# A change to a kernel

A Trainium2 kernel in raw Bass. Each change is traced through the code before it is run; then its result is given, and at the end why.

## The inputs

From the reference program:

~~~python
D_MODEL = 1024
BATCH = 1
SEQ = 256
DEPTH = 2
HEAD_DIM = 64
BRANCH_WIDTH = 256
N_HEADS_A = 4
IDX_HEADS = 4
IDX_DIM = 32
TOPK_MAX = 256
N_GROUPS_B = 4
GROUP_DIM_B = 64
CHUNK = 128
N_HEADS_C = 4
CONV_WIDTH = 3
Q_BLOCK = 128
ROPE_THETA = 10000.0
N_BRANCH = 4
N_EXPERT_GROUPS = 4
EXPERTS_PER_GROUP = 8
N_EXPERTS = N_EXPERT_GROUPS * EXPERTS_PER_GROUP
TOPK_IN_GROUP = 2
D_EXPERT = 256
MOE_BLOCK = 128
EPS = 1e-6
SPLIT_SIZES = (BRANCH_WIDTH, BRANCH_WIDTH, BRANCH_WIDTH,
               IDX_HEADS * IDX_DIM, IDX_DIM, IDX_HEADS,
               BRANCH_WIDTH, BRANCH_WIDTH,
               BRANCH_WIDTH, BRANCH_WIDTH, BRANCH_WIDTH,
               BRANCH_WIDTH, BRANCH_WIDTH, BRANCH_WIDTH,
               N_BRANCH * D_MODEL)
W_IN_COLS = sum(SPLIT_SIZES)
kernel_name = 'hybrid_gated_mixer_hmoe'
_drawn_inputs = setup_inputs
def setup_inputs(seed: int = 0) -> dict:
    key = jax.random.key(seed)
    ks = jax.random.split(key, 19)
    def nrm(k, shape, fan):
        return jax.random.normal(k, shape, jnp.float32) * fan ** -0.5
    def noise(k, shape, s):
        return jax.random.normal(k, shape, jnp.float32) * s
    return {
        'x': jax.random.normal(ks[0], (BATCH, SEQ, D_MODEL), jnp.float32),
        'positions': jnp.broadcast_to(jnp.arange(SEQ, dtype=jnp.int32), (BATCH, SEQ)),
        'norm1_g': 1.0 + noise(ks[1], (DEPTH, D_MODEL), 0.02),
        'w_in': nrm(ks[2], (DEPTH, D_MODEL, W_IN_COLS), D_MODEL),
        'sgu_ln_g': 1.0 + noise(ks[3], (DEPTH, BRANCH_WIDTH), 0.02),
        'sgu_ln_b': noise(ks[4], (DEPTH, BRANCH_WIDTH), 0.02),
        'w_spatial': nrm(ks[5], (DEPTH, N_GROUPS_B, CHUNK, CHUNK), CHUNK),
        'b_spatial': 1.0 + noise(ks[6], (DEPTH, N_GROUPS_B, CHUNK), 0.1),
        'conv_w': nrm(ks[7], (DEPTH, CONV_WIDTH, BRANCH_WIDTH), CONV_WIDTH),
        'w_branch': nrm(ks[8], (DEPTH, N_BRANCH, BRANCH_WIDTH, D_MODEL), BRANCH_WIDTH),
        'w_out': nrm(ks[9], (DEPTH, D_MODEL, D_MODEL), D_MODEL),
        'norm2_g': 1.0 + noise(ks[10], (DEPTH, D_MODEL), 0.02),
        'w_router_group': nrm(ks[11], (DEPTH, D_MODEL, N_EXPERT_GROUPS), D_MODEL),
        'b_router_group': noise(ks[12], (DEPTH, N_EXPERT_GROUPS), 0.01),
        'w_router_expert': nrm(ks[13], (DEPTH, D_MODEL, N_EXPERTS), D_MODEL),
        'b_router_expert': noise(ks[14], (DEPTH, N_EXPERTS), 0.01),
        'w_exp_gate': nrm(ks[15], (DEPTH, N_EXPERTS, D_MODEL, D_EXPERT), D_MODEL),
        'w_exp_up': nrm(ks[16], (DEPTH, N_EXPERTS, D_MODEL, D_EXPERT), D_MODEL),
        'w_exp_down': nrm(ks[17], (DEPTH, N_EXPERTS, D_EXPERT, D_MODEL), D_EXPERT),
        'norm_f_g': 1.0 + noise(ks[18], (D_MODEL,), 0.02),
    }
def setup_inputs(seed=0):
    import zlib
    import numpy as np
    out = dict(_drawn_inputs(seed))
    spreads = {}
    factors = {'sgu_ln_g': 3.628, 'sgu_ln_b': 3.573, 'b_router_group': 4.051, 'norm_f_g': 2.908}
    for name, (base, spread) in spreads.items():
        noise = np.random.default_rng([zlib.crc32(name.encode()), seed]).standard_normal(out[name].shape)
        drawn = base * np.exp(spread * noise) if base else spread * noise
        out[name] = __import__('jax').numpy.asarray(drawn.astype(out[name].dtype))
    for name, factor in factors.items():
        out[name] = (out[name] * factor).astype(out[name].dtype)
    return out
~~~

## The kernel

This version passes the check below. Parts that the changes do not touch are left out, as marked.

~~~python
import math
from contextlib import ExitStack
import numpy as np
import concourse.bass as bass
from concourse import mybir
F32 = mybir.dt.float32
F32R = mybir.dt.float32r
I32 = mybir.dt.int32
ACT = mybir.ActivationFunctionType
ALU = mybir.AluOpType
AX = mybir.AxisListType
D = 1024
T = 256
DEPTH = 2
P = 128
TT = T // P
C = D // P
# ... lines 18 to 22 left out
NE, NG, EG = 32, 4, 8
# ... lines 24 to 26 left out
ATT_SCALE = HD ** -0.5
# ... lines 28 to 37 left out
MIXER_UNITS = [("in", b[0], b[1], h)
# ... lines 39 to 43 left out
NU = len(MIXER_UNITS)
# ... lines 45 to 47 left out
MRING = 9
UNIT = 2048
HALF = UNIT // 2
SPLITS = 4
GE = 4
GROUPS = NE // GE
SLOTS = 32
MAXPASS = T // SLOTS
OFFSET = (0, 2)
# ... lines 57 to 62 stand in the diff
                ("d", 3), ("d", 4), ("d", 5), ("d", 6)))
NEXT_LOADS = [("gu", RP + k) for k in range(3)]
for _e in range(RD, NE):
    if _e + 2 < NE:
        NEXT_LOADS.append(("gu", _e + 2))
    NEXT_LOADS.append(("d", _e))
# ... lines 69 to 75 stand in the diff
    la_mm=2, la_max=2, la_exp=2, gate_prod=8, gate_sum=6, mid_mm=1, wide_mm=4, x_mid=2,
# ... lines 77 to 79 left out
    gu_mm=NE, silu_out=NE, hid_out=NE, hid_T=NE, hidT_out=NE, down_mm=NE, y_act=NE, y_dve=NE,
    scat_mm=4 * GROUPS, x_add=4 * GROUPS)
def build(nc, x_in, positions, norm1_g, w_in, sgu_ln_g, sgu_ln_b, w_spatial, b_spatial, conv_w, w_branch,
          w_out, norm2_g, w_rg, b_rg, w_re, b_re, w_eg, w_eu, w_ed, norm_f_g, out):
    ctx = ExitStack()
    with ctx:
# ... lines 86 to 90 left out
        LATE = 12 * UNIT
        ring = sb("ring", [P, LATE])
# ... lines 93 to 96 left out
        hT_hi = over("hT_hi", [P, C, T], LATE + 4 * UNIT)
        hT_lo = over("hT_lo", [P, C, T], LATE + 5 * UNIT)
        yT_hi = over("yT_hi", [P, 2, 2, T], LATE + 6 * UNIT)
        yT_lo = over("yT_lo", [P, 2, 2, T], LATE + 6 * UNIT + HALF)
        hT = late[:, 4 * UNIT:5 * UNIT].rearrange("p (c t) -> p c t", c=C)
        x = sb("x", [P, TT, D])
        wide = sb("wide", [P, TT, D])
# ... lines 104 to 106 left out
        br = sb("br", [P, 2, TT, 512])
# ... lines 108 to 115 left out
        ident = sb("ident", [P, P])
# ... lines 117 to 129 left out
        scal = sb("scal", [P, 64])
        g_rows = sb("g_rows", [2 * DEPTH * C, P])
        gT = sb("gT", [P, 2 * DEPTH * C])
# ... lines 133 to 157 left out
        hG = [b_.rearrange("p (c s) -> p c s", c=C) for b_ in
              (qkr[:, :, :].rearrange("p a n -> p (a n)"), yy[:, :, :, :].rearrange("p a t n -> p (a t n)"))]
        y_slots = [tmpP[:, :, :].rearrange("p a n -> p (a n)"), vl[:, :, :, :].rearrange("p a t n -> p (a t n)")]
        brf = br[:, :, :, :].rearrange("p a b n -> p (a b n)")
        scatT = brf[:, 256:512].rearrange("p (t s) -> p t s", t=TT)
        hid = brf[0:SLOTS, 512:1024].rearrange("p (a f) -> p a f", a=2)
# ... lines 164 to 170 left out
        ps = ctx.enter_context(nc.psum_tensor("ps", [P, 8, 512], F32))
        def sem(name):
            return ctx.enter_context(nc.semaphore(name))
        st_loaded = [sem(f"st_loaded{i}") for i in range(MRING)]
        gu_loaded = [sem(f"gu_loaded{i}") for i in range(RP)]
        d_loaded = [sem(f"d_loaded{i}") for i in range(RD)]
        x_loaded1 = sem("x_loaded1")
# ... lines 178 to 188 stand in the diff
            sem("xT_mm"), sem("xT_hi"), sem("xT_lo"), sem("first"), sem("ws_T"))
        ws_ready, block_out, rot_i, rot_a, idx_T = (
            sem("ws_ready"), sem("block_out"), sem("rot_i"), sem("rot_a"), sem("idx_T"))
# ... lines 192 to 203 left out
        mid_mm, x_mid, route_mm, gmax = sem("mid_mm"), sem("x_mid"), sem("route_mm"), sem("gmax")
# ... lines 205 to 208 left out
        pick_ok, wpick_ok, gath_mm, gath_out = (
            sem("pick_ok"), sem("wpick_ok"), sem("gath_mm"), sem("gath_out"))
        scat_T, scatT_out, gu_mm, silu_out = (
            sem("scat_T"), sem("scatT_out"), sem("gu_mm"), sem("silu_out"))
        hid_out, hid_T, hidT_out, down_mm = (
            sem("hid_out"), sem("hid_T"), sem("hidT_out"), sem("down_mm"))
        y_act, y_dve, scat_mm, x_add = sem("y_act"), sem("y_dve"), sem("scat_mm"), sem("x_add")
        x_slot, x_diff, x_pick, x_wpick, x_gath, x_hG = (
            sem("x_slot"), sem("x_diff"), sem("x_pick"), sem("x_wpick"), sem("x_gath"), sem("x_hG"))
        x_wT, x_scatT, x_load, x_gu, x_silu, x_hid = (
            sem("x_wT"), sem("x_scatT"), sem("x_load"), sem("x_gu"), sem("x_silu"), sem("x_hid"))
        x_end = sem("x_end")
        x_hT, x_hidT, x_dn, x_y, x_sc, x_sum = (
            sem("x_hT"), sem("x_hidT"), sem("x_dn"), sem("x_y"), sem("x_sc"), sem("x_sum"))
        def layer_count(layer):
            return lambda s_, v: (s_, PER_LAYER[s_.name] * layer + v)
# ... lines 225 to 260 left out
        AT = {"att": MRING * UNIT}
        AT.update({s_: s_ * UNIT for s_ in range(MRING)})
        LATE_AT = {"split": 0, "lo0": 2 * UNIT, "lo1": 3 * UNIT, "hT0": 4 * UNIT, "hT1": 5 * UNIT, "yT": 6 * UNIT}
        def pair_slot(e, l):
            name = PAIRS[l][e % RP]
            if name in LATE_AT:
                return late[:, LATE_AT[name]:LATE_AT[name] + 2 * UNIT]
            return ring[:, AT[name]:AT[name] + 2 * UNIT]
# ... lines 269 to 286 left out
        x_pair, x_down = ring[:, MRING * UNIT:(MRING + 2) * UNIT], ring[:, (MRING + 2) * UNIT:]
        inv_freq = (ROPE_THETA ** (-np.arange(0, HD, 2) / HD)).astype(np.float32)
        SMALL_LOADS = 3 + 3 * DEPTH
# ... lines 290 to 295 stand in the diff
        lmax, lneg, lsum, linv = (scal[:, 24 + 4 * i:28 + 4 * i] for i in range(4))
# ... lines 297 to 299 left out
        def square_of_x(t):
            nc.scalar.activation(wide[:, t, :], x[:, t, :], ACT.Square, accum_out=ss[:, t:t + 1]).then_inc(squares, 1)
        def preload_sqrt():
            nc.scalar.activation(spare, eps_t[:], ACT.Sqrt)
# ... lines 304 to 317 left out
        def g1_col(l, c):
            return gT[:, C * l + c:C * l + c + 1]
        def g2_col(l, c):
            return gT[:, C * (DEPTH + l) + c:C * (DEPTH + l) + c + 1]
        def keep_warm(k, bank_no):
            for _ in range(k):
                nc.tensor.matmul(ps[:, bank_no, 0:P], ones[:], ident[:], start=True, stop=True,
                                 skip_group_check=True)
        xp = [x[:, t, :].rearrange("p (q c) -> p c q", c=C) for t in range(TT)]
        xnp = [wide[:, t, :].rearrange("p (c q) -> p c q", c=C) for t in range(TT)]
        def bank(b, n=1):
            return ps[:, b, :] if n == 1 else ps[:, b:b + n, :]
        with nc.Block() as whole:
# ... lines 331 to 338 stand in the diff
                    L = layer_count(l)
# ... lines 340 to 344 left out
                    def three(dst, st, mv, start, stop):
                        mm(dst, st[0], mv[0], start=start, stop=False, skip_group_check=True)
                        mm(dst, st[0], mv[1], start=False, stop=False, skip_group_check=True)
                        return mm(dst, st[1], mv[0], start=False, stop=stop, skip_group_check=True)
# ... lines 349 to 354 left out
                    def emptied(k):
                        pe.wait_ge(*L(block_out, k + 1))
                        if k in (2, 3, 4):
                            pe.wait_ge(*L(tr_out, k - 1))
                    def in_half(v, use, layout):
                        b0 = 2 * (use % 2)
# ... lines 361 to 368 stand in the diff
                            emptied(use - 2)
# ... lines 370 to 379 left out
                        else:
# ... lines 381 to 383 left out
                            for m in range(2):
# ... lines 385 to 394 stand in the diff
                        in_half(2 * u + 1, use, layout)
                    def wide_unit(u, use, st, first_, last_):
                        for v in (2 * u, 2 * u + 1):
                            pe.wait_ge(*L(lo_done, v + 1))
# ... lines 399 to 402 left out
                            for n, (hf, t) in enumerate(order):
# ... lines 404 to 408 left out
                                    ins.then_inc(mid_mm, 1)
# ... lines 410 to 423 stand in the diff
                            for r in range(2):
# ... lines 425 to 446 left out
                    def y_tile(ring_at):
# ... lines 448 to 460 stand in the diff
                    in_unit(3, 1)
# ... lines 462 to 558 left out
                    def m_transposes(c0):
                        for b in range(2):
                            transposes([ps[:, 4 + c0 // 2 + b, T * k + P * t:T * k + P * t + P]
                                        for k in range(2) for t in range(TT)],
                                       [merged[:, t, P * (c0 + 2 * b + k):P * (c0 + 2 * b + k) + P]
# ... lines 564 to 570 stand in the diff
                        return lambda k, t: h_tile(2 * u + k, t)
                    wide_unit(32, 22, m_tile(0), True, False)
# ... lines 573 to 584 stand in the diff
                                                      x[:, t, P * c:P * c + P], ident[:])
                            if c % 4 == 3:
# ... lines 587 to 600 stand in the diff
                    mm(ps[:, 2, 32:96], ones[:], m0.broadcast_to([P, 2, NE]), start=False, stop=False,
# ... lines 602 to 605 left out
                    def gather(g, dst_done):
                        for b in range(2):
                            for c in range(4):
                                cc = 4 * b + c
                                for t in range(TT):
                                    ins = mm(ps[:, b, P * c:P * c + P], wide[:, t, P * cc:P * cc + P],
                                             pick[:, t, :], start=(t == 0), stop=(t == TT - 1),
# ... lines 613 to 621 stand in the diff
                        ins.then_inc(done, 1)
# ... lines 623 to 627 left out
                    def down(w, par, b, done):
                        w = w.rearrange("p (k d) -> p k d", k=2)
                        for k in range(2):
                            for q in range(4):
                                ins = mm(ps[32 * q:32 * q + 32, b, 0:256], hidT[:, par, k, :],
                                         w[:, k, 256 * q:256 * q + 256], start=(k == 0), stop=(k == 1))
                        ins.then_inc(done, 1)
                    def wpick_transposes(done):
                        for t in range(TT):
                            ins = nc.tensor.transpose(ps[:, 7, P * t:P * t + P], wpick[:, t, :], ident[:])
                        ins.then_inc(done, 1)
                    def gather_group(g):
# ... lines 640 to 654 stand in the diff
                        if e >= 2:
# ... lines 656 to 681 left out
                    for e in range(NE):
# ... lines 683 to 699 left out
                        if e == NE // 2:
                            pe.wait_ge(*L(passes_ok, 1))
# ... lines 702 to 741 stand in the diff
                for t in range(TT):
                    sp.dma_start(x[:, t, :], x_v[t]).then_inc((x_loaded, x_loaded1)[t], 16)
# ... lines 744 to 747 left out
                for l in range(DEPTH):
# ... lines 749 to 785 left out
                    def extra_pass(g):
                        n = sp.snap(extra)
                        for i in range(GE):
                            sp.wait_ge(x_dn, 4 * n + i + 1)
                            for part, src in enumerate((w_eg_v, w_eu_v)):
                                sp.dma_start(x_pair[:, part * UNIT:(part + 1) * UNIT]
                                             .rearrange("p (c f) -> p c f", c=C),
                                             src[l * NE + g * GE + i]).then_inc(x_load, 16)
                            sp.dma_start(x_down.rearrange("p (k d) -> p k d", k=2), w_ed_v[l * NE + g * GE + i])\
                                .then_inc(x_load, 16)
                        sp.reg_add(extra, extra, 1)
                    with sp.If(most > 1):
                        sp.wait_ge(*L(gu_mm, NE))
                        sp.wait_ge(*L(down_mm, NE))
                        with sp.Fori(1, most):
                            with sp.Fori(0, GROUPS) as g:
                                extra_pass(g)
# ... lines 803 to 812 stand in the diff
                act.dma_start(pos_i[:], positions[0].rearrange("(t p) -> p t", p=P),
                              allow_slow_non_contiguous=True).then_inc(pos_loaded, 16)
                for k, src in enumerate((norm1_g, norm2_g)):
                    act.dma_start(g_rows[DEPTH * C * k:DEPTH * C * (k + 1), :],
# ... lines 817 to 826 stand in the diff
                    small = small_all[:, l, :]
                    def hi(u):
                        act.wait_ge(st_loaded[stage(u, l)], 16 * (NU // MRING * l + u // MRING + 1))
# ... lines 830 to 839 left out
                    def hi_half(v, l):
                        act.wait_ge(st_loaded[stage(v // 2, l)], 16 * (NU // MRING * l + 1))
                        A(half_view(split_hi[:, v, :], v), raw_half(v, l), ACT.Copy)\
                            .then_inc(hi_done, 1)
                    def token_evac(k, dst, b0, func=ACT.Copy, n=512):
                        act.wait_ge(*L(half_used, 2 * LAST_UNIT[k] + 2))
# ... lines 846 to 858 stand in the diff
                        A(yT_hi[:, at, :, :], ps[:, b0, :], ACT.Copy).then_inc(yT_hi_out, 1)
# ... lines 860 to 876 left out
                    def softmax_exp(t, buf):
                        w = P * (t + 1)
                        act.wait_ge(*L(la_max, t + 1))
                        for s_ in range(NH):
                            ins = A(buf[:, s_, 0:w], buf[:, s_, 0:w], ACT.Exp, bias=lneg[:, s_:s_ + 1],
                                    scale=ATT_SCALE, accum_out=lsum[:, s_:s_ + 1])
# ... lines 883 to 891 stand in the diff
# ... lines 892 to 991 left out
# ... lines 992 to 998 stand in the diff
# ... lines 999 to 1003 left out
# ... lines 1004 to 1022 stand in the diff
                    A(rt[:, 0:8], rt[:, 8:16], ACT.Exp).then_inc(gexp, 1)
                    act.wait_ge(*L(emax, 1))
                    A(rt[:, 16:32], rt[:, 64:80], ACT.Exp).then_inc(eexp, 1)
# ... lines 1026 to 1051 left out
                    def extra_pass():
                        n = act.snap(extra)
                        act.wait_ge(x_wT, n + 1)
                        A(scatT, ps[:, 7, 0:2 * P], ACT.Copy).then_inc(x_scatT, 1)
                        for i in range(GE):
                            act.wait_ge(x_gu, 4 * n + i + 1)
                            A(silu[:, 0, :], ps[:, 2, 0:64], ACT.Silu).then_inc(x_silu, 1)
                            act.wait_ge(x_hT, 4 * n + i + 1)
                            A(hidT[:, 0, :, :], ps[:, 4, 0:2 * SLOTS], ACT.Copy).then_inc(x_hidT, 1)
                        act.reg_add(extra, extra, 1)
# ... lines 1062 to 1066 left out
                    with act.If(most > 1):
# ... lines 1068 to 1070 left out
                        act.wait_ge(x_sum, act.snap(extra))
                        act.sem_inc(x_end, 1)
                for t in range(TT):
# ... lines 1074 to 1079 stand in the diff
                    nc.gpsimd.memset(freq[:, i:i + 1], float(inv_freq[i]))
# ... lines 1081 to 1133 left out
                for l in range(DEPTH):
# ... lines 1135 to 1190 left out
                    for j in range(2, 7):
                        hf = j % 2
                        pool.wait_ge(*L(gate_prod, j + 1))
                        m = merged[:, :, 512 * hf:512 * hf + 512]
# ... lines 1195 to 1203 stand in the diff
                        return ap.rearrange("p (i o) -> p i o", o=1).broadcast_to([P, GE, SLOTS])
# ... lines 1205 to 1240 left out
            def _(dve):
# ... lines 1242 to 1279 left out
                for l in range(DEPTH):
# ... lines 1281 to 1285 left out
                    def lo_half(v):
                        dve.wait_ge(*L(hi_done, v + 1))
# ... lines 1288 to 1299 stand in the diff
                        dve.wait_ge(*L(half_used, 2 * LAST_UNIT[k] + 2))
                        V.tensor_tensor(dst, src.rearrange("p (m t) -> p m t", m=2),
                                        ir_bc[:].rearrange("p (o t) -> p o t", o=1).broadcast_to([P, 2, T]),
                                        ALU.mult).then_inc(tr_out, 1)
# ... lines 1304 to 1431 left out
                    def gate(j, use):
                        hf = j % 2
                        dve.wait_ge(*L(block_out, use + 1))
                        dst = merged[:, :, 512 * hf:512 * hf + 512] if j < 2 else sig[:]
# ... lines 1436 to 1450 stand in the diff
                    for t in range(TT):
# ... lines 1452 to 1540 left out
                    for t in range(TT):
                        dve.wait_ge(*(L(mid_mm, 1), L(half_used, 2 * NU))[t])
                        for hf in range(2):
                            xs = x[:, t, 512 * hf:512 * hf + 512]
                            ins = V.tensor_tensor(xs, xs, bank(2 * hf + t), ALU.add)
# ... lines 1546 to 1559 stand in the diff
                        ins = V.scalar_tensor_tensor(rl[:, t, :], ps[:, t, 0:NG + NE], ir[:, t:t + 1],
# ... lines 1561 to 1595 left out
                    def pick_group(g):
                        if g >= 1:
                            dve.wait_ge(*L(gath_mm, 2 * g))
                            dve.wait_ge(*L(wpick_ok, g))
                        V.tensor_tensor(pick.rearrange("p t (i s) -> p t i s", i=GE),
                                        rankm[:, :, GE * g:GE * g + GE].rearrange("p t (i o) -> p t i o", o=1)
                                        .broadcast_to([P, TT, GE, SLOTS]),
                                        slot_no[:].rearrange("p (o a s) -> p o a s", o=1, a=1)
                                        .broadcast_to([P, TT, GE, SLOTS]), ALU.is_equal).then_inc(pick_ok, 1)
# ... lines 1605 to 1651 left out
                    for e in range(NE):
                        g, i = e // GE, e % GE
                        if i == 0 and g + 1 < GROUPS:
# ... lines 1655 to 1660 stand in the diff
                        for q in (2, 3):
# ... lines 1662 to 1669 stand in the diff
                    add_group(GROUPS - 1, (7, 0, 1, 2))
                    def extra_pass():
# ... lines 1672 to 1691 left out
                        ins.then_inc(x_sum, 1)
                        dve.reg_add(extra, extra, 1)
                    with dve.If(most > 1):
# ... lines 1695 to 1707 stand in the diff
def kernel(**inputs):
# ... lines 1709 to 1714 left out
    for name in _INS:
        a = _np.ascontiguousarray(inputs[name])
        arrays[f"in_{name}"] = a
        args.append(nc.dram_tensor(f"in_{name}", a.shape, _mybir.dt.from_np(a.dtype), kind="ExternalInput").ap())
    args.append(nc.dram_tensor("out_0", (1, T, D), F32, kind="ExternalOutput").ap())
# ... lines 1720 to 1722 left out
~~~

## The check

Each version is built for the chip and then run in the instruction-level simulator with its race detector on. The run must end, and the outputs must be finite and agree with the reference within bounds. A version can fail by a data race, a semaphore race, a deadlock, NaN or inf, wrong values, a read of memory that it has not written, or a refusal by the build. The simulator fills memory that was never written with NaN and refuses most reads of bytes that still belong to an earlier tile.

## Change 1, to the kernel above

~~~diff
--- before.py
+++ after.py
@@ -57,6 +57,8 @@
 PAIRS = (("att", 0, 2, 4, 6, "split"), ("att", 2, 4, 6, 0, "split"))
 DOWNS = (("att", "yT", 8, "lo0", "lo1", "hT1", "hT0"), ("att", 8, "yT", "lo0", "lo1", "hT1", "hT0"))
 RP, RD = 6, 7
+XT_GROUPS = ((0,), (1, 2), (3, 4), (5, 6), (7,))
+XT_GROUP_OF = (0, 1, 1, 2, 2, 3, 3, 4)
 FIRST_LOADS = ((("gu", 0), ("d", 0), ("gu", 1), ("gu", 2), ("gu", 3), ("gu", 4), ("d", 1), ("d", 2), ("gu", 5),
                 ("d", 3), ("d", 4), ("d", 5), ("d", 6)),
                (("gu", 0), ("d", 0), ("gu", 1), ("gu", 2), ("gu", 3), ("d", 1), ("d", 2), ("gu", 4), ("gu", 5),
@@ -69,7 +71,7 @@
 PG2, PBS, PCW, PBR = 0, C, C + 4, C + 10
 NSMALL = PBR + NG + NE
 PER_LAYER = dict(
-    hi_done=2 * NU, lo_done=2 * NU, half_used=2 * NU, xn_act=1, xn_pool=1, tr_out=3, diag_ok=1, ir_mm=1, xT_mm=12, xT_hi=10, xT_lo=10,
+    hi_done=2 * NU, lo_done=2 * NU, half_used=2 * NU, xn_act=1, xn_dve=1, tr_out=3, diag_ok=1, ir_mm=1, xT_mm=13, xT_hi=10, xT_lo=12,
     first=1, ws_T=1, ws_ready=1, block_out=22, rot_i=2, rot_a=2, idx_T=1, idx_out=1, rel_mm=2, rel_out=2,
     qk_T=1, qk_out=1, zc_mm=2, zc_out=2, zabs=4, zln=2, zarg=2, zexp=2, pT_mm=4, pT_out=4, pv_mm=4, y_out=4,
     conv_y=1, ln_var=1, ln_root=1, vn_dve=1, vn_done=1, sgu_mm=1, yb_done=1, yT_mm=3, yT_hi_out=4, yT_lo_out=4,
@@ -178,11 +180,12 @@
         x_loaded, pos_loaded, g1_loaded, once_loaded = (sem("x_loaded"), sem("pos_loaded"), sem("g1_loaded"),
                                                         sem("once_loaded"))
         layer_loaded, gain_loaded = sem("layer_loaded"), sem("gain_loaded")
-        out_stored, out_ready, x_out = sem("out_stored"), sem("out_ready"), sem("x_out")
+        out_stored, x_out = sem("out_stored"), sem("x_out")
+        out_act, out_dve, gained = sem("out_act"), sem("out_dve"), sem("gained")
         tab, dve_c, pool_c = sem("tab"), sem("dve_c"), sem("pool_c")
         squares, root, inv_rms = sem("squares"), sem("root"), sem("inv_rms")
-        hi_done, lo_done, half_used, xn_act, xn_pool = (
-            sem("hi_done"), sem("lo_done"), sem("half_used"), sem("xn_act"), sem("xn_pool"))
+        hi_done, lo_done, half_used, xn_act, xn_dve = (
+            sem("hi_done"), sem("lo_done"), sem("half_used"), sem("xn_act"), sem("xn_dve"))
         tr_out, diag_ok, ir_mm, gain_mm, gain_out = (
             sem("tr_out"), sem("diag_ok"), sem("ir_mm"), sem("gain_mm"), sem("gain_out"))
         xT_mm, xT_hi, xT_lo, first, ws_T = (
@@ -290,6 +293,7 @@
         trig = tmpP[:, :, :].rearrange("p a n -> p (a n)")
         ang, red, freq, turn = trig[:, 0:64], trig[:, 64:128], trig[:, 128:160], trig[:, 160:224]
         gain = ring[:, 0:D]
+        xg = ring[:, UNIT:2 * UNIT].rearrange("p (t d) -> p t d", t=TT)
         posf = scal[:, 0:TT]
         ss, var, sd, ir, nt = (scal[:, 2 * i:2 * i + 2] for i in range(1, 6))
         top8 = scal[:, 16:24]
@@ -331,8 +335,9 @@
             @whole.tensor
             def _(pe):
                 pe.wait_ge(pool_c, 2)
-                keep_warm(24, 3)
+                keep_warm(13, 3)
                 extra = pe.alloc_register("pe_extra_passes")
+                passes = []
                 pe.reg_mov(extra, 0)
                 pe.sem_inc(x_dn, 1)
                 for l in range(DEPTH):
@@ -361,8 +366,6 @@
                         h = MIXER_UNITS[v // 2][3]
                         n = unit_cols(v // 2)
                         pe.wait_ge(*L(lo_done, v + 1))
-                        if v < 4:
-                            pe.wait_ge(*L(xT_lo, v + 1))
                         chunks = [(4 * h + 2 * (v % 2) + k, k) for k in range(2)]
                         begin, end = chunks[0][0] == 0, chunks[-1][0] == C - 1
                         if begin and use >= 2:
@@ -385,10 +388,17 @@
                                 outs.append((ps[:, b0 + 1, T * m:T * m + T],
                                              lambda c, k, m=m: w_tile(v, k, BW + P * m, P),
                                              lambda c, k: h_tile(c), m == 0))
-                        for dst, st, mv, opens in outs:
+                        if v < 4:
                             for c, k in chunks:
-                                ins = three(dst, st(c, k), mv(c, k), begin and k == 0 and opens,
-                                            end and k == 1)
+                                pe.wait_ge(*L(xT_lo, XT_GROUP_OF[c] + 1))
+                                for dst, st, mv, opens in outs:
+                                    ins = three(dst, st(c, k), mv(c, k), begin and k == 0 and opens,
+                                                end and k == 1)
+                        else:
+                            for dst, st, mv, opens in outs:
+                                for c, k in chunks:
+                                    ins = three(dst, st(c, k), mv(c, k), begin and k == 0 and opens,
+                                                end and k == 1)
                         ins.then_inc(half_used, 1)
                     def in_unit(u, use, layout="natural"):
                         in_half(2 * u, use, layout)
@@ -410,14 +420,14 @@
                                 elif first_ and last_ and v % 2 == 1 and n == 1:
                                     ins.then_inc(wide_mm, 1)
                             ins.then_inc(half_used, 1)
-                    def x_transposes(after):
-                        for t in range(TT):
-                            pe.wait_ge(*after[t])
-                            for c in range(C):
-                                ins = nc.tensor.transpose(ps[:, 4 + c // 2, T * (c % 2) + P * t:T * (c % 2) + P * t + P],
-                                                          x[:, t, P * c:P * c + P], ident[:])
-                                if t == TT - 1 and c % 2 == 1:
-                                    ins.then_inc(xT_mm, 1)
+                    def xT_at(c):
+                        at = T * ((c - 1) % 2) if c else 0
+                        return ps[:, 3 + (c + 1) // 2, at:at + T]
+                    def x_transposes(t, c0, c1):
+                        for c in range(c0, c1):
+                            ins = nc.tensor.transpose(xT_at(c)[:, P * t:P * t + P], x[:, t, P * c:P * c + P], ident[:])
+                            if t == TT - 1 and c == XT_GROUPS[XT_GROUP_OF[c]][-1]:
+                                ins.then_inc(xT_mm, 1)
                     def logits(qk, t, b0, done):
                         w = P * (t + 1)
                         for m in range(2):
@@ -448,13 +458,17 @@
                         return lambda k, t: (yT_hi[:, ring_at, k, P * t:P * t + P],
                                              yT_lo[:, ring_at, k, P * t:P * t + P])
                     if l == 0:
+                        pe.wait_ge(x_loaded, 16)
+                        x_transposes(0, 0, C)
                         pe.wait_ge(g1_loaded, 32)
                         nc.tensor.transpose(ps[:, 2, 0:2 * DEPTH * C], g_rows[:], ident[0:2 * DEPTH * C, 0:2 * DEPTH * C])\
                             .then_inc(gain_mm, 1)
-                        x_transposes([(x_loaded, 16), (x_loaded1, 16)])
+                        pe.wait_ge(x_loaded1, 16)
+                        x_transposes(1, 0, C)
                     else:
-                        last = layer_count(l - 1)
-                        x_transposes([last(x_add, 4 * GROUPS - 2), last(x_add, 4 * GROUPS)])
+                        for k in range(4):
+                            pe.wait_ge(*layer_count(l - 1)(x_add, 4 * GROUPS - 3 + k))
+                            x_transposes(k // 2, C // 2 * (k % 2), C // 2 * (k % 2) + C // 2)
                     in_unit(0, 0)
                     in_unit(1, 0)
                     in_unit(2, 1)
@@ -564,7 +578,7 @@
                                         for k in range(2) for t in range(TT)], xT_mm)
                     m_transposes(0)
                     in_unit(31, 21)
-                    pe.wait_ge(*L(xT_lo, 6))
+                    pe.wait_ge(*L(xT_lo, 7))
                     def m_tile(u):
                         if u < 2:
                             return lambda k, t: (yT_hi[:, u, k, P * t:P * t + P], yT_lo[:, u, k, P * t:P * t + P])
@@ -573,12 +587,12 @@
                     pe.wait_ge(*L(gate_sum, 6))
                     m_transposes(4)
                     wide_unit(33, 22, m_tile(1), False, False)
-                    pe.wait_ge(*L(xT_lo, 8))
+                    pe.wait_ge(*L(xT_lo, 9))
                     wide_unit(34, 22, m_tile(2), False, False)
                     wide_unit(35, 22, m_tile(3), False, True)
                     pe.wait_ge(layer_loaded, 16 * 5 * (l + 1))
+                    keep_warm(4, 7)
                     for t in range(TT):
-                        keep_warm(4, 7)
                         pe.wait_ge(*L(x_mid, t + 1))
                         for c in range(C):
                             ins = nc.tensor.transpose(ps[:, 4 + 2 * t + c // 4, P * (c % 4):P * (c % 4) + P],
@@ -587,14 +601,12 @@
                                 ins.then_inc(xT_mm, 1)
                     for t in range(TT):
                         for c in range(C):
-                            if c == 0:
-                                pe.wait_ge(*L(xT_lo, 8 + t + 1))
-                            elif c == 4:
-                                pe.wait_ge(*L(xT_hi, 8 + t + 1))
+                            if c % 4 == 0:
+                                pe.wait_ge(*(L(xT_lo, 10), L(xT_lo, 11), L(xT_lo, 12), L(xT_hi, 10))[2 * t + c // 4])
                             ins = mm(ps[:, t, 0:NG + NE], hT[:, c, P * t:P * t + P], wr[:, c, :],
                                      start=(c == 0), stop=(c == C - 1), skip_group_check=True)
                         ins.then_inc(route_mm, 1)
-                    keep_warm(13, 7)
+                    keep_warm(11, 7)
                     pe.wait_ge(*L(member_ok, 1))
                     m0, m1 = member[:, 0:1, :], member[:, 1:2, :]
                     mm(ps[:, 2, 0:64], incl_T[:], member[:], start=True, stop=False, skip_group_check=True)
@@ -613,9 +625,11 @@
                                              skip_group_check=True)
                             if dst_done is gath_mm or b == 1:
                                 ins.then_inc(dst_done, 1)
-                    def gate_up(w, hg, i, b, done):
+                    def gate_up(w, hg, i, b, done, second_half=None):
                         w = w.rearrange("p (s c f) -> p s c f", s=2, c=C)
                         for c in range(C):
+                            if c == C // 2 and second_half is not None:
+                                pe.wait_ge(*second_half)
                             for j in range(4):
                                 ins = mm(ps[32 * j:32 * j + 32, b, 0:P], hg[:, c, SLOTS * i:SLOTS * i + SLOTS],
                                          w[:, :, c, 64 * j:64 * j + 64], start=(c == 0), stop=(c == C - 1))
@@ -640,15 +654,16 @@
                         pe.wait_ge(*L(pick_ok, g + 1))
                         if g == 0:
                             pe.wait_ge(*L(xn_act, 1))
-                            pe.wait_ge(*L(xn_pool, 1))
+                            pe.wait_ge(*L(xn_dve, 1))
                         if g >= 3:
                             pe.wait_ge(*L(x_add, 4 * (g - 2)))
                         gather(g, gath_mm)
                     def gate_up_expert(e):
                         pe.wait_ge(*gu_loads(e, l))
                         if e % GE == 0:
-                            pe.wait_ge(*L(gath_out, 2 * (e // GE) + 2))
-                        gate_up(pair_slot(e, l), hG[e // GE % 2], e % GE, 2 + e % 2, gu_mm)
+                            pe.wait_ge(*L(gath_out, 2 * (e // GE) + 1))
+                        gate_up(pair_slot(e, l), hG[e // GE % 2], e % GE, 2 + e % 2, gu_mm,
+                                L(gath_out, 2 * (e // GE) + 2) if e % GE == 0 else None)
                     def down_expert(e):
                         pe.wait_ge(*d_loads(e, l))
                         pe.wait_ge(*L(hidT_out, e + 1))
@@ -702,40 +717,49 @@
                             most = pe.value_load(npass[0:1, 0:1], min_val=1, max_val=MAXPASS)
                     keep_warm(4, 1)
                     scatter_group(GROUPS - 1, (7, 0, 1, 2), False)
-                    def extra_pass():
-                        n = pe.snap(extra)
-                        pe.wait_ge(x_pick, n + 1)
-                        gather(0, x_gath)
-                        pe.wait_ge(x_wpick, n + 1)
-                        wpick_transposes(x_wT)
-                        pe.wait_ge(x_hG, n + 1)
-                        for i in range(GE):
-                            pe.wait_ge(x_load, 192 * n + 48 * (i + 1))
-                            gate_up(x_pair, hG[0], i, 2, x_gu)
-                            pe.wait_ge(x_hid, 4 * n + i + 1)
-                            for k in range(2):
-                                ins = mm(ps[:, 4, SLOTS * k:SLOTS * k + SLOTS], hid[:, 0, k::2],
-                                         ident[0:SLOTS, 0:SLOTS], start=True, stop=True)
-                            ins.then_inc(x_hT, 1)
-                            pe.wait_ge(x_hidT, 4 * n + i + 1)
-                            if i >= 1:
-                                pe.wait_ge(x_y, 4 * n + i)
-                            down(x_down, 0, 5, x_dn)
-                        pe.wait_ge(x_y, 4 * n + 4)
-                        pe.wait_ge(x_scatT, n + 1)
-                        for k in range(4):
-                            t, hf = k // 2, k % 2
-                            ins = mm(bank((7, 0, 1, 4)[k]), scatT[:, t, :], y_slots[0][:, 512 * hf:512 * hf + 512],
-                                     start=True, stop=True)
-                        ins.then_inc(x_sc, 1)
-                        pe.reg_add(extra, extra, 1)
-                    with pe.If(most > 1):
-                        with pe.Fori(1, most):
-                            with pe.Fori(0, GROUPS):
-                                extra_pass()
-                        pe.wait_ge(x_sum, pe.snap(extra))
-                        keep_warm(1, 3)
-                    keep_warm(10, 3)
+                    fork = nc.cur_bb
+                    pe.br_cmp(most, 1, on_true=f"pe_more_{l}", on_false=f"pe_go_on_{l}", comp_op="IS_GT")
+                    nc.switch_bb(f"pe_go_on_{l}")
+                    passes.append((most, fork))
+                last = nc.cur_bb
+                pe.br("pe_end")
+                def extra_pass():
+                    n = pe.snap(extra)
+                    pe.wait_ge(x_pick, n + 1)
+                    gather(0, x_gath)
+                    pe.wait_ge(x_wpick, n + 1)
+                    wpick_transposes(x_wT)
+                    pe.wait_ge(x_hG, n + 1)
+                    for i in range(GE):
+                        pe.wait_ge(x_load, 192 * n + 48 * (i + 1))
+                        gate_up(x_pair, hG[0], i, 2, x_gu)
+                        pe.wait_ge(x_hid, 4 * n + i + 1)
+                        for k in range(2):
+                            ins = mm(ps[:, 4, SLOTS * k:SLOTS * k + SLOTS], hid[:, 0, k::2],
+                                     ident[0:SLOTS, 0:SLOTS], start=True, stop=True)
+                        ins.then_inc(x_hT, 1)
+                        pe.wait_ge(x_hidT, 4 * n + i + 1)
+                        if i >= 1:
+                            pe.wait_ge(x_y, 4 * n + i)
+                        down(x_down, 0, 5, x_dn)
+                    pe.wait_ge(x_y, 4 * n + 4)
+                    pe.wait_ge(x_scatT, n + 1)
+                    for k in range(4):
+                        t, hf = k // 2, k % 2
+                        ins = mm(bank((7, 0, 1, 4)[k]), scatT[:, t, :], y_slots[0][:, 512 * hf:512 * hf + 512],
+                                 start=True, stop=True)
+                    ins.then_inc(x_sc, 1)
+                    pe.reg_add(extra, extra, 1)
+                for l in range(DEPTH):
+                    most, fork = passes[l]
+                    nc.switch_bb(f"pe_more_{l}", parent=fork)
+                    with pe.Fori(1, most):
+                        with pe.Fori(0, GROUPS):
+                            extra_pass()
+                    pe.wait_ge(x_sum, pe.snap(extra))
+                    keep_warm(1, 3)
+                    pe.br(f"pe_go_on_{l}")
+                nc.switch_bb("pe_end", parent=last)
             @whole.sync
             def _(sp):
                 x_v = x_in[0].rearrange("(t p) d -> t p d", p=P)
@@ -803,10 +827,8 @@
                 sp.wait_ge(*L(gu_mm, max(e for e in range(NE) if PAIRS[DEPTH - 1][e % RP] == 0) + 1))
                 sp.dma_start(gain, norm_f_g.rearrange("(o n) -> o n", o=1).broadcast_to([P, D]))\
                     .then_inc(gain_loaded, 16)
-                out_v = out[0].rearrange("(t p) d -> t p d", p=P)
-                for t in range(TT):
-                    sp.wait_ge(out_ready, t + 1)
-                    sp.dma_start(out_v[t], wide[:, t, :]).then_inc(out_stored, 16)
+                sp.wait_ge(out_dve, 1)
+                sp.dma_start(out[0][P:2 * P, :], wide[:, 1, :]).then_inc(out_stored, 16)
                 sp.wait_ge(out_stored, 16 * TT)
             @whole.scalar
             def _(act):
@@ -817,10 +839,10 @@
                                   src.rearrange("l (c p) -> (l c) p", p=P)).then_inc(g1_loaded, 16)
                 extra = act.alloc_register("act_extra_passes")
                 act.reg_mov(extra, 0)
+                act.wait_ge(pool_c, 1)
+                preload_sqrt()
                 act.wait_ge(gain_mm, 1)
                 nc.scalar.activation(gT[:], ps[:, 2, 0:2 * DEPTH * C], ACT.Copy).then_inc(gain_out, 1)
-                act.wait_ge(pool_c, 1)
-                preload_sqrt()
                 for l in range(DEPTH):
                     L = layer_count(l)
                     A = nc.scalar.activation
@@ -846,13 +868,13 @@
                         for t in range(TT):
                             ins = A(dst[:, t, :], ps[:, b0 + t, 0:n], func, scale=ir[:, t:t + 1])
                         ins.then_inc(block_out, 1)
-                    def xT_hi_parts(banks):
+                    def xT_hi_parts(*groups):
                         act.wait_ge(gain_out, 1)
-                        for b in banks:
-                            act.wait_ge(*L(xT_mm, b + 1))
-                            for j in range(2):
-                                c = 2 * b + j
-                                ins = A(hT_hi[:, c, :], ps[:, 4 + b, T * j:T * j + T], ACT.Copy, scale=g1_col(l, c))
+                        for g in groups:
+                            act.wait_ge(*L(xT_mm, g + 1))
+                            for c in XT_GROUPS[g]:
+                                at = T * ((c - 1) % 2) if c else 0
+                                ins = A(hT_hi[:, c, :], ps[:, 3 + g, at:at + T], ACT.Copy, scale=g1_col(l, c))
                             ins.then_inc(xT_hi, 1)
                     def yT_high(k, at, b0):
                         act.wait_ge(*L(yT_mm, k))
@@ -883,9 +905,9 @@
                         ins.then_inc(la_exp, 1)
                     if l == 0:
                         hi_half(0, 0)
-                    xT_hi_parts((0, 1))
+                    xT_hi_parts(0, 1)
                     hi_half(1, l)
-                    xT_hi_parts((2, 3))
+                    xT_hi_parts(2, 3, 4)
                     hi(1)
                     if l > 0:
                         preload_sqrt()
@@ -992,7 +1014,7 @@
                     hi(31)
                     def mT_high(k, dst, b0):
                         for b in range(2):
-                            act.wait_ge(*L(xT_mm, k + b + 1))
+                            act.wait_ge(*L(xT_mm, k + b + 2))
                             A(dst(b), ps[:, b0 + b, :], ACT.Copy).then_inc(xT_hi, 1)
                     mT_high(4, lambda b: yT_hi[:, b, :, :], 4)
                     hi(32)
@@ -1004,19 +1026,14 @@
                     hi(35)
                     act.wait_ge(*L(half_used, 2 * NU - 1))
                     preload_sqrt()
-                    def route_evac(t):
-                        act.wait_ge(*L(xT_mm, 8 + 2 * t + 2))
-                        for c in range(4, C):
-                            ins = A(hT[:, c, P * t:P * t + P], ps[:, 5 + 2 * t, P * (c - 4):P * (c - 4) + P], ACT.Copy,
-                                    scale=g2_col(l, c))
-                        ins.then_inc(xT_hi, 1)
-                    act.wait_ge(*L(x_mid, 1))
-                    square_of_x(0)
-                    route_evac(0)
-                    act.wait_ge(*L(x_mid, 2))
-                    route_evac(1)
-                    square_of_x(1)
+                    for t in range(TT):
+                        act.wait_ge(*L(x_mid, t + 1))
+                        square_of_x(t)
                     root_of_mean(act, 2 * l + 1)
+                    act.wait_ge(*L(xT_mm, 13))
+                    for c in range(4, C):
+                        ins = A(hT[:, c, P:2 * P], ps[:, 7, P * (c - 4):P * (c - 4) + P], ACT.Copy, scale=g2_col(l, c))
+                    ins.then_inc(xT_hi, 1)
                     act.wait_ge(inv_rms, 2 * l + 2)
                     A(xnp[0], xp[0], ACT.Copy, scale=ir[:, 0:1]).then_inc(xn_act, 1)
                     act.wait_ge(*L(gmax, 1))
@@ -1074,6 +1091,11 @@
                     act.wait_ge(*layer_count(DEPTH - 1)(x_add, 4 * (GROUPS - 1) + 2 * t + 2))
                     square_of_x(t)
                 root_of_mean(act, 2 * DEPTH)
+                act.wait_ge(gained, 1)
+                act.wait_ge(inv_rms, 2 * DEPTH + 1)
+                nc.scalar.activation(wide[:, 0, :], xg[:, 0, :], ACT.Copy, scale=ir[:, 0:1]).then_inc(out_act, 1)
+                act.wait_ge(out_act, 1)
+                act.dma_start(out[0][0:P, :], wide[:, 0, :]).then_inc(out_stored, 16)
             @whole.gpsimd
             def _(pool):
                 for i in range(HD // 2):
@@ -1195,9 +1217,6 @@
                         nc.gpsimd.tensor_tensor(m, m, sig[:], ALU.add).then_inc(gate_sum, 1)
                     nc.gpsimd.tensor_tensor(slot_cur[:], slot_no[:], ones[:, 0:SLOTS], ALU.mult).then_inc(x_slot, 1)
                     pool.reg_add(writes, writes, 1)
-                    pool.wait_ge(inv_rms, 2 * l + 2)
-                    nc.gpsimd.tensor_tensor(xnp[1], xp[1], ir[:, 1:2].rearrange("p (o a) -> p o a", a=1)
-                                            .broadcast_to([P, C, P]), ALU.mult).then_inc(xn_pool, 1)
                     def by_slot(ap):
                         return ap.rearrange("p (i s) -> p i s", i=GE)
                     def by_expert(ap):
@@ -1288,12 +1307,12 @@
                         V.tensor_tensor(half_view(split_lo[:, v % SPLITS, :], v), raw_half(v, l),
                                         half_view(split_hi[:, v % SPLITS, :], v).bitcast(F32),
                                         ALU.subtract).then_inc(lo_done, 1)
-                    def xT_lo_parts(banks):
-                        for b in banks:
-                            dve.wait_ge(*L(xT_hi, b + 1))
-                            for j in range(2):
-                                c = 2 * b + j
-                                ins = V.scalar_tensor_tensor(hT_lo[:, c, :], ps[:, 4 + b, T * j:T * j + T], g1_col(l, c),
+                    def xT_lo_parts(*groups):
+                        for g in groups:
+                            dve.wait_ge(*L(xT_hi, g + 1))
+                            for c in XT_GROUPS[g]:
+                                at = T * ((c - 1) % 2) if c else 0
+                                ins = V.scalar_tensor_tensor(hT_lo[:, c, :], ps[:, 3 + g, at:at + T], g1_col(l, c),
                                                              hT_hi[:, c, :].bitcast(F32), ALU.mult, ALU.subtract)
                             ins.then_inc(xT_lo, 1)
                     def scaled_evac(k, dst, src):
@@ -1436,15 +1455,15 @@
                         V.tensor_tensor(dst, sig[:], br[:, hf, :, :], ALU.mult).then_inc(gate_prod, 1)
                     def mT_low(k, dst, hi_part, b0):
                         for b in range(2):
-                            dve.wait_ge(*L(xT_hi, k + b + 1))
+                            dve.wait_ge(*L(xT_hi, k + b + 2))
                             V.tensor_tensor(dst(b), ps[:, b0 + b, :].rearrange("p (k t) -> p k t", k=2),
                                             hi_part(b).bitcast(F32), ALU.subtract).then_inc(xT_lo, 1)
                     if l == 0:
                         lo_half(0)
-                    xT_lo_parts((0, 1))
+                    xT_lo_parts(0, 1)
                     dve.wait_ge(*L(lo_done, 1))
                     lo_half(1)
-                    xT_lo_parts((2, 3))
+                    xT_lo_parts(2, 3, 4)
                     lo(1)
                     inverse_rms(dve, link, 2 * l)
                     dve.wait_ge(inv_rms, 2 * l + 1)
@@ -1546,14 +1565,17 @@
                         ins.then_inc(x_mid, 1)
                     V.memset(rt[:, 96:112], -TAKEN)
                     dve.wait_ge(gain_out, 1)
-                    g2_part = gT[:, C * (DEPTH + l):C * (DEPTH + l) + 4].rearrange("p (c o) -> p c o", o=1)\
-                        .broadcast_to([P, 4, P])
-                    for t in range(TT):
-                        dve.wait_ge(*L(xT_mm, 8 + 2 * t + 1))
-                        V.tensor_tensor(hT[:, 0:4, P * t:P * t + P], bank(4 + 2 * t).rearrange("p (c s) -> p c s", c=4),
+                    for k in range(3):
+                        t, c0 = k // 2, 4 * (k % 2)
+                        g2_part = gT[:, C * (DEPTH + l) + c0:C * (DEPTH + l) + c0 + 4]\
+                            .rearrange("p (c o) -> p c o", o=1).broadcast_to([P, 4, P])
+                        dve.wait_ge(*L(xT_mm, 9 + k + 1))
+                        V.tensor_tensor(hT[:, c0:c0 + 4, P * t:P * t + P],
+                                        bank(4 + k).rearrange("p (c s) -> p c s", c=4),
                                         g2_part, ALU.mult).then_inc(xT_lo, 1)
                     inverse_rms(dve, link, 2 * l + 1)
                     dve.wait_ge(inv_rms, 2 * l + 2)
+                    V.tensor_scalar(xnp[1], xp[1], ir[:, 1:2], None, ALU.mult).then_inc(xn_dve, 1)
                     dve.wait_ge(once_loaded, 16 * SMALL_LOADS)
                     for t in range(TT):
                         dve.wait_ge(*L(route_mm, t + 1))
@@ -1655,6 +1677,8 @@
                             gather_out(g + 1)
                         if i == 1 and g >= 1:
                             add_group(g - 1, (7, 0, 7, 0))
+                        if i == GE - 1 and g + 2 < GROUPS:
+                            pick_group(g + 2)
                         if e + 2 < NE:
                             hidden_expert(e + 2)
                         dve.wait_ge(*L(down_mm, e + 1))
@@ -1662,8 +1686,6 @@
                             ins = V.tensor_copy(y_slots[g % 2][SLOTS * i:SLOTS * i + SLOTS, 256 * q:256 * q + 256],
                                                 ps[32 * q:32 * q + 32, 5 + e % 2, 0:256])
                         ins.then_inc(y_dve, 1)
-                        if i == GE - 1 and g + 2 < GROUPS:
-                            pick_group(g + 2)
                         if e == NE // 2:
                             dve.wait_ge(*L(passes_ok, 1))
                             most = dve.value_load(npass[0:1, 0:1], min_val=1, max_val=MAXPASS)
@@ -1695,13 +1717,17 @@
                         with dve.Fori(1, most):
                             with dve.Fori(0, GROUPS):
                                 extra_pass()
+                        dve.wait_ge(x_sum, dve.snap(extra))
+                        V.memset(scal[:, 59:60], 0.0)
                     V.memset(scal[:, 59:60], 0.0).then_inc(x_out, 1)
+                dve.wait_ge(gain_loaded, 16)
+                for t in range(TT):
+                    dve.wait_ge(*layer_count(DEPTH - 1)(x_add, 4 * (GROUPS - 1) + 2 * t + 2))
+                    V.tensor_tensor(xg[:, t, :], x[:, t, :], gain, ALU.mult).then_inc(gained, 1)
                 inverse_rms(dve, link, 2 * DEPTH)
-                dve.wait_ge(gain_loaded, 16)
+                dve.wait_ge(gained, 2)
                 dve.wait_ge(inv_rms, 2 * DEPTH + 1)
-                for t in range(TT):
-                    V.scalar_tensor_tensor(wide[:, t, :], x[:, t, :], ir[:, t:t + 1], gain, ALU.mult, ALU.mult)\
-                        .then_inc(out_ready, 1)
+                V.tensor_scalar(wide[:, 1, :], xg[:, 1, :], ir[:, 1:2], None, ALU.mult).then_inc(out_dve, 1)
 _INS = ["x", "positions", "norm1_g", "w_in", "sgu_ln_g", "sgu_ln_b", "w_spatial", "b_spatial", "conv_w",
         "w_branch", "w_out", "norm2_g", "w_router_group", "b_router_group", "w_router_expert",
         "b_router_expert", "w_exp_gate", "w_exp_up", "w_exp_down", "norm_f_g"]
~~~

### Trace

**1. Hunks in order.**
- New `XT_GROUPS`. Counts become xT_mm 13, xT_hi 10, xT_lo 12, and `xn_dve` replaces `xn_pool`.
- New semaphores `out_act`, `out_dve`, `gained`. New view `xg` = ring columns 2048..4095.
- PE: shorter warm-up in bank 3. `in_half` waits per chunk and swaps its loops for v < 4. Transposes use banks 3..7, and layer 1 waits by quarter.
- PE middle: thresholds 6→7 and 8→9, one `keep_warm(4,7)`, new router waits, `gate_up` split wait, extra passes moved out of line.
- SP/ACT: output split, earlier `preload_sqrt`, regrouped evacuations, `route_evac` removed.
- Pool loses `xnp[1]`. DVE takes `xnp[1]`, three router quarters, an earlier `pick_group`, and `xg`.

**2. Transpose addresses.** `3 + (c + 1) // 2` gives c=0 bank 3, c=1,2 bank 4, c=3,4 bank 5, c=5,6 bank 6, c=7 bank 7. The offset `T * ((c - 1) % 2)` is 0, 256, 0, 256, 0, 256, 0 for c=1..7. The readers use `3 + g` and the same offset. The increment falls at t=1 on c=0, 2, 4, 6, 7, so five in all.

**3. Counts.**
- xT_mm: 5 + 4 (merged) + 4 (router) = 13.
- xT_hi: 5 + 4 + 1 = 10.
- xT_lo: 5 + 4 + 3 = 12.

`mT_high(4,..)` now waits for 6 and 7, the first two after five. `mT_low` has the same shift. PE waits 7 and 9 are 5+2 and 5+4. All agree.

**4. Does bank 3 get overwritten early?** Use 1 (`in_unit(2, 1)`) writes banks 2 and 3 with no `emptied`. Before it, v=3 waits `XT_GROUP_OF[7] + 1` = 5, so DVE has read all five groups, and each DVE read follows ACT's through xT_hi. In layer 0, bank 2 holds the gains, which ACT reads before `gain_out`, and that precedes xT_hi. On entry to layer 1, bank 3 held expert 31's gate/up. Its readers precede hid_out, down and the last scatter, which x_add closes.

**5. Layer 1 quarters.** The last scatter uses banks (7,0,1,2). Waits are 29, 30, 31, 32 for (t0,c0-3), (t0,c4-7), (t1,c0-3), (t1,c4-7). x_add runs in that quarter order, the same order that the final wait `4 * (GROUPS - 1) + 2 * t + 2` assumes. Bank 7 is first written at k=1, after x_add 30, while its reader finished at 29. Banks 0, 1 and 2 are free at 32, before `in_unit(0, 0)`.

**6. Loop swap in `in_half`.** Does a second start clear a partial sum? Start needs `begin and k == 0 and opens`, so only chunk 0 carries it. In the printed layout m=0 opens and m=1 finds clear bits and overwrites. The Trainium skill's PSUM page allows a first_mm only on the first matmul of the bank when columns are disjoint. At c=1 both accumulate. The lists of the other layouts are left out; their list order stays the same.

Chunks wait as follows: v=0 for 1, 2; v=1 for 2, 3; v=2 for 3, 4; v=3 for 4, 5. DVE runs parts 0, 1, then `lo_half(1)`, then 2, 3, 4. ACT runs parts 0, 1, `hi_half(1)`, then 2, 3, 4. v=0 needs only the first stretch, so no cycle forms.

**7. Router quarters.** DVE k=0,1,2 takes banks 4, 5, 6 at xT_mm 10, 11, 12. ACT takes bank 7 at 13. PE writes bank `4 + 2*t + c//4`, which matches. PE reader waits are lo 10, lo 11, lo 12, hi 10. `keep_warm(11, 7)` overwrites bank 7 after hi 10. `keep_warm(4, 7)` comes after xT_lo 9, so the merged halves in bank 7 have been read. Do the `hT` writes hit `hT_hi` while merged tiles are in use there? Units 34 and 35 precede the router transposes on PE, and matmuls complete in order, so xT_mm 10 closes it.

**8. `xnp[1]` on DVE.** It overwrites `wide[:, 1]`, which ACT's square wrote. The square feeds root_of_mean, then inverse_rms, then `dve.wait_ge(inv_rms, 2 * l + 2)`. The operands are SBUF fp32 with a [P,1] scalar, which is legal. PE waits `xn_dve` before gather 0. Moving `square_of_x(1)` ahead leaves x_mid 2, which follows half_used 2*NU. The removed Pool wait guarded only the removed product among the printed lines.

**9. Split gather wait.** `gath_out` 2g+1 admits c < 4, and 2g+2 is awaited at c == 4. This is right if one engine copies both halves in order. The only visible caller of `gather_out` is DVE; its body is left out. gath_mm is raised per bank b, b=0 being chunks 0..3, so a per-half copy fits the two counts.

**10. Earlier `pick_group(g + 2)`.** For g=0, e=3 it waits gath_mm 4 and wpick_ok 2, before `hidden_expert(5)` instead of after it. gath_mm 4 was already needed by `gather_out(1)` at e=0. wpick_ok 2 needs Pool's group 1 work, which may need group 0's wpick transposes on PE. Their position is left out. A hang would require them behind expert 5's hidden result, which nothing printed shows. This one stays open but weak.

**11. Out-of-line passes.** The extra body uses no layer-dependent `L`. Both arms rejoin at `pe_go_on_l`, and `pe_end` follows `last`. On the taken arm x_sum is still awaited. About 256·2/32 = 16 tokens per expert, if two experts are picked per token, against 32 slots makes the branch rarely taken. Block naming rests on the builder.

**12. Output.** Who last used ring columns 2048..4095? Pair slot 0 spans 0..4095, and in layer 1 `PAIRS[1][4] == 0`, last e=28. SP waits gu_mm 29 before loading `gain`, and DVE waits gain_loaded before writing `xg`. The order therefore reaches PE's reads. Gain occupies 0..1023, disjoint from `xg`. `x_pair` starts at 9 units.

DVE waits its own x_add, and the new x_sum wait covers extra passes. ACT waits gained 1 and inv_rms before reading `xg[:,0]`, then out_act before its DMA. DVE waits gained 2. The square writes of `wide` precede root. Both DMAs raise out_stored, and SP waits 32, the full total, so neither share can be mistaken.

**13. Start.** `preload_sqrt` follows pool_c 1. Gain evacuation follows gain_mm, which needs only x_loaded and g1_loaded; no cycle.

**14. Weighing.** The riskiest new access is `xg` over the expert slot, closed by the gu_mm 29 wait through `gain_loaded`. Bank 3 is closed by xT_lo 5. Open points are the hidden `gather_out`, the `pick_group` move and the branch builder. The forecast is a pass.

Verdict before the run: it passes the check (chance of passing: 83 in 100).

### Result

The version passed the check.

## Why change 1 passed

A near version failed with a data race:

~~~text
RaceCondition: Single-core race (core 0)
READ(x) without proper synchronization with prior op WRITE(x) which is DVE instruction #1023, but this READ is only synchronized with DVE instructions through #1022.
Prior Instruction I-11211 : DVE TensorTensor wait:S[scat_mm]>=61 out=[dt.float32@x_set:[[2048, 128], [1, 512]]] in=[dt.float32@x_set:[[2048, 128], [1, 512]], dt.float32@ps_set+3584:[[4096, 128], [1, 512]]] op=AluOpType.add  update:S[x_add]++1
[cut]
~~~

From that version to this one:

~~~diff
--- before.py
+++ after.py
@@ -1718,7 +1718,10 @@
                             with dve.Fori(0, GROUPS):
                                 extra_pass()
+                        dve.wait_ge(x_sum, dve.snap(extra))
+                        V.memset(scal[:, 59:60], 0.0)
                     V.memset(scal[:, 59:60], 0.0).then_inc(x_out, 1)
                 dve.wait_ge(gain_loaded, 16)
                 for t in range(TT):
+                    dve.wait_ge(*layer_count(DEPTH - 1)(x_add, 4 * (GROUPS - 1) + 2 * t + 2))
                     V.tensor_tensor(xg[:, t, :], x[:, t, :], gain, ALU.mult).then_inc(gained, 1)
                 inverse_rms(dve, link, 2 * DEPTH)
~~~

The easiest place to break is the final product `V.tensor_tensor(xg[:, t, :], x[:, t, :], gain, ALU.mult)`, which now reads `x` before `inverse_rms`. In the old tail DVE first waited for `inv_rms`. ACT's squares feed that, and they wait for the same `x_add` counts. The early product loses this protection and needs its own wait.

`dve.wait_ge(*layer_count(DEPTH - 1)(x_add, 4 * (GROUPS - 1) + 2 * t + 2))` supplies it. With 8 groups, the last layer's count is 30 for t=0 and 32 for t=1, or 62 and 64 in absolute terms.

The near version lacks that line. Its message names an add into `x` at offset 0 from PSUM offset 3584 (bank 7), waiting for `scat_mm` 61 and raising `x_add`. That is the first add of the last group, token tile 0, first half. The reader is not printed; it is likely the first `xg` product.

The deciding rule is that DVE program order does not make a read after a write safe. The message shows it ("only synchronized with DVE instructions through #1022"), and the Trainium skill's VectorE page says the same of the chip.

The other added wait, `dve.wait_ge(x_sum, dve.snap(extra))`, orders the adds of extra passes. The message does not show what its absence would do.

The trace in hindsight. The forecast was right. Step 12 decided it with "DVE waits its own x_add, and the new x_sum wait covers extra passes". Step 14 ranked the reuse of the ring slot as the riskiest access, although the near failure lies in the read of `x`.

Step 13 is false where it says the gain evacuation "needs only x_loaded and g1_loaded". PE also begins with `pe.wait_ge(pool_c, 2)`, and `x_transposes(0, 0, C)` stands in front.

Steps 6, 8, 9 and 10 rested partly on left-out lines. Step 11's claim that the branch is rarely taken is a guess. The pass settles the build of the hand-made branches, and for the simulated run the moved `pick_group` and the split `gath_out` wait. Whether the extra passes ran is not shown.

To carry over. When a VectorE read is moved ahead of a wait that indirectly covered earlier VectorE writes of the same buffer, check that a wait or an explicit drain still covers the last of those writes to what it reads.
